# A change to a kernel

A Trainium2 kernel in Tile. Each change is traced through the code before it is run; then its result is given, and at the end why.

## The reference

~~~python
import numpy as np
def setup_inputs():
    batch, length, dim = (32, 4096, 256)
    window_size = 64
    stride = 32
    return {'x': np.random.randn(batch, length, dim).astype(np.float32), 'window_size': window_size, 'stride': stride}
def reference(x: np.ndarray, window_size: int, stride: int) -> np.ndarray:
    batch, length, dim = x.shape
    n_windows = (length - window_size) // stride + 1
    result = np.zeros((batch, n_windows, window_size, dim), dtype=np.float32)
    for i in range(n_windows):
        start = i * stride
        result[:, i] = x[:, start:start + window_size].copy()
    return result
import numpy as _np_drawn
_drawn = setup_inputs
def setup_inputs():
    _np_drawn.random.seed(210685406)
    return _drawn()
~~~

## The kernel

This version passes the check below.

~~~python
from contextlib import ExitStack
import concourse.bass as bass
import concourse.tile as tile
from concourse import mybir
from concourse._compat import with_exitstack
DIRECT, IN, OUT = 32768, 16384, 16384
class Copier:
    def __init__(self, nc, tc, x, out, B, L, D, W, S, n_win):
        assert W == 2 * S and L % S == 0
        self.nc, self.tc, self.x, self.out = nc, tc, x, out
        self.B = B
        self.blk = S * D
        self.nb = L // S
        self.nw = n_win
        self.total = 0
        self.done = tc.alloc_semaphore("done")
    def xap(self, block, dims):
        return bass.AP(self.x.tensor, self.x.offset + block * self.blk, dims)
    def oap(self, elem, dims):
        return bass.AP(self.out.tensor, self.out.offset + elem, dims)
    def count(self, dma):
        dma.then_inc(self.done, 16)
        self.total += 16
    def windows(self, q, b, w0, n, half=None, piece=DIRECT, count=None):
        blk = self.blk
        size = 2 * blk if half is None else blk
        off = blk if half else 0
        (count or self.count)(
            q.dma_start(
                out=self.oap((b * self.nw + w0) * 2 * blk + off, [[2 * blk, n], [1, size]]),
                in_=bass.AP(
                    self.x.tensor,
                    self.x.offset + (b * self.nb + w0) * blk + off,
                    [[blk, n], [1, size]],
                ),
                max_dma_last_dim=piece,
            )
        )
    def load(self, q, t, b):
        return q.dma_start(
            out=t[:, :], in_=self.xap(b * self.nb, [[self.blk, self.nb], [1, self.blk]]),
            max_dma_last_dim=IN,
        )
    def store(self, q, t, b, half, p0=0, n=None):
        blk = self.blk
        n = self.nb if n is None else n
        w = b * self.nw + p0 - half
        return q.dma_start(
            out=self.oap(w * 2 * blk + half * blk, [[2 * blk, n], [1, blk]]),
            in_=t[p0 : p0 + n, :],
            max_dma_last_dim=OUT,
        )
class Staging:
    def __init__(self, c, pool, dtype, batches, bufs):
        self.c, self.batches = c, batches
        self.tiles = [pool.tile([128, c.blk], dtype, name=f"xb{i}") for i in range(bufs)]
        self.loaded = [c.tc.alloc_semaphore(f"loaded{i}") for i in range(bufs)]
        self.stored = [c.tc.alloc_semaphore(f"stored{i}") for i in range(bufs)]
    def load(self, q, g):
        n, i = divmod(g, len(self.tiles))
        if n:
            q.wait_ge(self.stored[i], 32 * n)
        self.c.load(q, self.tiles[i], self.batches[g]).then_inc(self.loaded[i], 16)
    def store(self, q, g):
        n, i = divmod(g, len(self.tiles))
        q.wait_ge(self.loaded[i], 16 * (n + 1))
        if g == len(self.batches) - 1:
            for half, p0, rows in ((0, 0, 112), (0, 112, 15), (1, 1, 15), (1, 16, 112)):
                self.c.count(self.c.store(q, self.tiles[i], self.batches[g], half, p0, rows))
            return
        for half in (0, 1):
            self.c.store(q, self.tiles[i], self.batches[g], half).then_inc(self.stored[i], 16)
    def wait_stored(self, q, g):
        n, i = divmod(g, len(self.tiles))
        q.wait_ge(self.stored[i], 32 * (n + 1))
    def run(self, q):
        bufs = len(self.tiles)
        for first in range(0, len(self.batches), bufs):
            group = range(first, min(first + bufs, len(self.batches)))
            for g in group:
                self.load(q, g)
            for g in group:
                self.store(q, g)
@with_exitstack
def kernel_body(
    ctx: ExitStack,
    tc: tile.TileContext,
    x: bass.AP,
    window_size: bass.AP,
    stride: bass.AP,
    out: bass.AP,
):
    nc = tc.nc
    W, S = int(window_size), int(stride)
    B, L, D = x.shape
    n_win = (L - W) // S + 1
    assert out.shape == (B, n_win, W, D)
    c = Copier(nc, tc, x, out, B, L, D, W, S, n_win)
    staged = [*range(1, B - 3, 3), B - 2, 0]
    direct = [b for b in range(B) if b not in staged]
    pool = ctx.enter_context(tc.tile_pool(name="xb", bufs=1))
    st = Staging(c, pool, x.dtype, staged, 6)
    ring_d, ring_s = nc.sync, nc.scalar
    spilled = staged[:-1]
    waits = {b: [g for g, n in enumerate(spilled) if abs(n - b) == 1] for b in direct}
    per, loads, stores = 6, 6 * 17, 34
    def first(b):
        return 0 if b - 1 not in spilled else 8 if len(waits[b]) == 2 else 15
    def rest_parts(b):
        if len(waits[b]) == 2:
            return [(0, 8), (120, 7)]
        return [(0 if b - 1 in spilled else 112, 15)]
    def stored_turn(b):
        return max(
            [(g // per) * (loads + per * stores) + loads + (g % per + 1) * stores for g in waits[b]],
            default=0,
        )
    with tc.tile_critical():
        st.run(ring_s)
        turns = share = 0
        rests = []
        def rest(slack):
            nonlocal turns
            for b in list(rests):
                if turns >= stored_turn(b) + slack:
                    rests.remove(b)
                    for g in waits[b]:
                        st.wait_stored(ring_d, g)
                    for w, n in rest_parts(b):
                        c.windows(ring_d, b, w, n)
                        turns += 3
        for b in direct:
            for j in range(7):
                at = turns % (loads + per * stores)
                share += 12 if at < loads else 9
                if share >= 12:
                    share -= 12
                    turns += 4
                    c.windows(ring_d, b, first(b) + 16 * j, 16, 0)
                    c.windows(ring_d, b, first(b) + 16 * j, 16, 1)
                else:
                    turns += 3
                    c.windows(ring_d, b, first(b) + 16 * j, 16)
            rests.append(b)
            rest(34)
        rest(-10000)
        ring_d.wait_ge(c.done, c.total)
_INS = ['x', 'window_size', 'stride']
_OUTS = [((32, 127, 64, 256), 'float32')]
_NUMBERS = {'window_size': 64, 'stride': 32}
def kernel(**inputs):
    import numpy as _np
    import concourse.bacc as _bacc
    import concourse.tile as _tile
    from concourse import mybir as _mybir
    from concourse.bass_utils import run_bass_kernel_spmd as _run
    nc = _bacc.Bacc("TRN2", target_bir_lowering=False, num_devices=1)
    arrays, args = {}, []
    for name in _INS:
        if name in _NUMBERS:
            args.append(_NUMBERS[name])
            continue
        a = _np.ascontiguousarray(inputs[name])
        if a.dtype.kind in "iu":
            a = a.astype(_np.int64)
        arrays[f"in_{name}_dram"] = a
        args.append(nc.dram_tensor(f"in_{name}_dram", a.shape, _mybir.dt.from_np(a.dtype), kind="ExternalInput").ap())
    for i, (shape, dtype) in enumerate(_OUTS):
        dt = _mybir.dt.from_np(_np.dtype(dtype))
        args.append(nc.dram_tensor(f"out_{i}_dram", shape, dt, kind="ExternalOutput").ap())
    with _tile.TileContext(nc) as tc:
        kernel_body(tc, *args)
    r = _run(nc, [arrays], core_ids=[0])
    got = tuple(r.results[0][f"out_{i}_dram"] for i in range(len(_OUTS)))
    return got[0]
~~~

## The check

Each version is built for the chip and then run in the instruction-level simulator with its race detector on. The run must end, and the outputs must be finite and agree with the reference within bounds. A version can fail by a data race, a semaphore race, a deadlock, NaN or inf, wrong values, a read of memory that it has not written, or a refusal by the build. The simulator fills memory that was never written with NaN and refuses most reads of bytes that still belong to an earlier tile. Tile gives a tile its slot at its first write; tiles of one tag take their slots in the order in which the code first writes them, while other ready work may be reordered; a deadlock over slots is found when the kernel is built.

## Change 1, to the kernel above

~~~diff
--- before.py
+++ after.py
@@ -4,6 +4,7 @@
 from concourse import mybir
 from concourse._compat import with_exitstack
 DIRECT, IN, OUT = 32768, 16384, 16384
+PIECES = (32768,)
 class Copier:
     def __init__(self, nc, tc, x, out, B, L, D, W, S, n_win):
         assert W == 2 * S and L % S == 0
@@ -14,6 +15,8 @@
         self.nw = n_win
         self.total = 0
         self.done = tc.alloc_semaphore("done")
+        self.last = tc.alloc_semaphore("last")
+        self.last_total = 0
     def xap(self, block, dims):
         return bass.AP(self.x.tensor, self.x.offset + block * self.blk, dims)
     def oap(self, elem, dims):
@@ -21,6 +24,9 @@
     def count(self, dma):
         dma.then_inc(self.done, 16)
         self.total += 16
+    def count_last(self, dma):
+        dma.then_inc(self.last, 16)
+        self.last_total += 16
     def windows(self, q, b, w0, n, half=None, piece=DIRECT, count=None):
         blk = self.blk
         size = 2 * blk if half is None else blk
@@ -66,7 +72,7 @@
         q.wait_ge(self.loaded[i], 16 * (n + 1))
         if g == len(self.batches) - 1:
             for half, p0, rows in ((0, 0, 112), (0, 112, 15), (1, 1, 15), (1, 16, 112)):
-                self.c.count(self.c.store(q, self.tiles[i], self.batches[g], half, p0, rows))
+                self.c.count_last(self.c.store(q, self.tiles[i], self.batches[g], half, p0, rows))
             return
         for half in (0, 1):
             self.c.store(q, self.tiles[i], self.batches[g], half).then_inc(self.stored[i], 16)
@@ -96,7 +102,7 @@
     n_win = (L - W) // S + 1
     assert out.shape == (B, n_win, W, D)
     c = Copier(nc, tc, x, out, B, L, D, W, S, n_win)
-    staged = [*range(1, B - 3, 3), B - 2, 0]
+    staged = [*range(1, B - 3, 3), B - 2]
     direct = [b for b in range(B) if b not in staged]
     pool = ctx.enter_context(tc.tile_pool(name="xb", bufs=1))
     st = Staging(c, pool, x.dtype, staged, 6)
@@ -110,41 +116,44 @@
         if len(waits[b]) == 2:
             return [(0, 8), (120, 7)]
         return [(0 if b - 1 in spilled else 112, 15)]
-    def stored_turn(b):
-        return max(
-            [(g // per) * (loads + per * stores) + loads + (g % per + 1) * stores for g in waits[b]],
-            default=0,
-        )
+    soft = tc.alloc_semaphore("soft")
+    soft_total = 0
+    near = tc.alloc_semaphore("near")
+    def mark(dma):
+        dma.then_inc(near, 16)
+    def count_soft(dma):
+        nonlocal soft_total
+        dma.then_inc(soft, 16)
+        soft_total += 16
     with tc.tile_critical():
         st.run(ring_s)
         turns = share = 0
         rests = []
-        def rest(slack):
-            nonlocal turns
-            for b in list(rests):
-                if turns >= stored_turn(b) + slack:
-                    rests.remove(b)
-                    for g in waits[b]:
-                        st.wait_stored(ring_d, g)
-                    for w, n in rest_parts(b):
-                        c.windows(ring_d, b, w, n)
-                        turns += 3
+        todo = 7 * len(direct)
         for b in direct:
             for j in range(7):
                 at = turns % (loads + per * stores)
-                share += 12 if at < loads else 9
+                share += 9 if at < loads else 3
                 if share >= 12:
                     share -= 12
                     turns += 4
                     c.windows(ring_d, b, first(b) + 16 * j, 16, 0)
-                    c.windows(ring_d, b, first(b) + 16 * j, 16, 1)
+                    c.windows(ring_d, b, first(b) + 16 * j, 16, 1, count=mark if todo == 3 else None)
                 else:
                     turns += 3
-                    c.windows(ring_d, b, first(b) + 16 * j, 16)
+                    c.windows(ring_d, b, first(b) + 16 * j, 16, count=mark if todo == 3 else None)
+                todo -= 1
             rests.append(b)
-            rest(34)
-        rest(-10000)
+        ring_r = nc.gpsimd
+        ring_r.wait_ge(near, 16)
+        for i, b in enumerate(sorted(rests, key=lambda b: max(waits[b], default=0))):
+            for g in waits[b]:
+                st.wait_stored(ring_r, g)
+            for w, n in rest_parts(b):
+                c.windows(ring_r, b, w, n, None, PIECES[i % 1], count_soft)
         ring_d.wait_ge(c.done, c.total)
+        ring_d.wait_ge(soft, soft_total)
+        ring_d.wait_ge(c.last, c.last_total)
 _INS = ['x', 'window_size', 'stride']
 _OUTS = [((32, 127, 64, 256), 'float32')]
 _NUMBERS = {'window_size': 64, 'stride': 32}
~~~

### Trace

1. Hunks, in order.
- `PIECES = (32768,)`: a new constant.
- `Copier.__init__` gains semaphore `last` and counter `last_total`.
- `count_last` increments `last` by 16.
- The final staged batch's four stores move from `done` to `last`.
- `staged` loses batch 0, so its final element becomes B-2 = 30.
- `stored_turn` goes; semaphores `soft` and `near` and helpers `mark` and `count_soft` arrive.
- The direct loop has new share weights (9 and 3), a countdown `todo`, and a `mark` at `todo == 3`.
- `rest` is removed; the rest windows now go out on `nc.gpsimd` after a wait on `near`.
- The end waits cover `done`, `soft` and `last`.

2. The sets. `range(1, 29, 3)` gives 1, 4, ..., 28, ten batches; with 30 there are eleven, g = 0..10. `direct` is 0, 2, 3, 5, 6, ..., 26, 27, 29, 31, which is 21 batches; 11 + 21 = 32. `spilled = staged[:-1]` is now 1..28 by threes, and 30 falls out of it. Question: does 30 still spill into 29 and 31?

3. A full store has n = 128 rows. Half 0 starts at window b*127, so row 127 lands in window 0 of b+1. Half 1 starts at b*127 - 1, so row 0 lands in window 126 of b-1. For g = 10 the test `g == len(self.batches) - 1` holds, and the pieces are half 0 rows 0..111 and 112..126, and half 1 rows 1..15 and 16..127. With `w = b * self.nw + p0 - half` these write windows 0..126 in each half, all inside batch 30. Leaving 30 out of `spilled` therefore matches what it writes.

4. Coverage of direct batches.
- b = 0: neighbour 1 gives `waits[0] = [0]`; `first` is 0 since -1 is not spilled; the loop writes windows 0..111 and the rest is (112, 15), reaching 126. Batch 1's spill into window 126 is overwritten by the rest.
- b = 2: `waits = [0]`, `first` = 15, loop 15..126, rest (0, 15); the spill is window 0.
- b = 15: neighbour 16 gives `waits = [5]`, `first` 0, rest (112, 15).
- b = 29: 28 is g = 9 and 30 is not spilled, so there is one wait, `first` 15, rest (0, 15).
- b = 31: no waits, `first` 0, rest (112, 15), and no spill reaches it.

No batch has two waits now, so the (0, 8), (120, 7) form is never taken. Each output window is written, and loop windows never meet a spilled window.

5. Can a rest be issued before the spill it must overwrite? `st.wait_stored(ring_r, g)` stands before each `c.windows(ring_r, ...)`. For g = 0 it waits `stored[0] >= 32`, and for g = 9 (n = 1, i = 3) `stored[3] >= 64`. Each staged batch but the last adds 16 twice, so 32 needs both full increments. DMAs on one queue complete in no fixed order, so could a later batch's increment fill the 32? The load for g = 6 waits `self.stored[i], 32 * n` = 32, its stores wait for that load, and only then come further increments. The wait at 32 can be met only by g = 0's pair.

6. Slots: six tiles of 8192 fp32, as before. Group 0 is g 0..5 and group 1 is g 6..10 on slots 0..4. Load g = 10 waits `stored[4] >= 32`, and its stores wait `loaded[4] >= 32`. Slot 5 is used once. Tile reuse is ordered by those waits.

7. `near`. `todo` starts at 147 and falls by one per trip, so it equals 3 once, at b = 31, j = 4. Either branch then passes `mark`: the single full-window DMA, or the half 1 DMA of a split. `near` gets exactly 16, and `ring_r.wait_ge(near, 16)` can be met by nothing else. That DMA bypasses `done`; does the end still cover it? gpsimd issues every rest after the wait on `near`, and sync waits for all of `soft`, so it is covered through `soft`. In a split, half 0 still uses `self.count`.

8. Totals at the end. `soft` gets one DMA per direct batch: 21 * 16 = 336, and `soft_total` is read after the loop has filled it. `last` gets 4 * 16 = 64; `st.run` is traced first, so `last_total` is 64 at the wait. `done` now counts only sync DMAs, and `c.total` is read after the last of them. All three waits ask for the whole sum, so partial increments of DMAs in flight cannot satisfy them early.

9. Staged stores that do not count into `done`: each g in 0..9 has a direct neighbour, such as g = 0 in `waits[0]` and g = 9 in `waits[27]` and `waits[29]`. gpsimd waits for all of them before the corresponding soft DMAs, so the end covers them too. Loads are covered by the stores that waited for them.

10. Deadlock? Sync issues direct copies without any wait until the end. Scalar waits only on `loaded` and `stored`, which it feeds earlier in its own stream. gpsimd waits on sync's `near` and scalar's `stored`. Sync's final waits depend on both, and neither depends on those. The graph has no cycle.

11. Python and operands. `windows(ring_r, b, w, n, None, PIECES[i % 1], count_soft)` matches the parameters half, piece, count; `i % 1` is 0, giving 32768. `per`, `loads` and `stores` still exist for `at`; `turns` is local. The Trainium skill's DMA page lists plain DMAs from GpSimd as software-generated and legal, and here there is no cast or transpose. Each rest has 15 rows of 64 KiB, few descriptors. How the builder cuts a 64 KiB row on this queue is not shown.

12. Removed waits: the old sync-side `wait_stored` calls moved with the rest copies to gpsimd. Pacing by turn count is dropped too, which ordered nothing. Rest windows against direct windows are disjoint (0..111 against 112..126, or 15..126 against 0..14), so two queues writing one batch do not overlap.

13. Weighing. No fault was met. The riskiest new access is the gpsimd write of a window that a staged store has dirtied; `st.wait_stored(ring_r, g)` closes it. The remaining doubt is the new queue's handling of large rows in the build. The forecast is that the version should pass.

Verdict before the run: it passes the check (chance of passing: 90 in 100).

### Result

The version passed the check. It also gave the right result on a Trainium2 chip.

## Why change 1 passed

A near version failed with a semaphore race:

~~~text
SemaphoreRace: Pool (I-321) waits for semaphore $100 done >= 3200, which can be met by SP (I-117) (incremented it to 16), SP (I-118) (incremented it to 32), SP (I-119) (incremented it to 48), SP (I-120) (incremented it to 64), SP (I-121) (incremented it to 80), SP (I-122) (incremented it to 96), SP (I-123) (incremented it to 112), SP (I-124) (incremented it to 128), SP (I-125) (incremented it to 144), SP (I-126) (incremented it to 160), SP (I-127) (incremented it to 176), SP (I-128) (incremented it to 192), SP (I-129) (incremented it to 208), SP (I-130) (incremented it to 224), SP (I-131) (incremented it to 240), SP (I-132) (incremented it to 256), SP (I-133) (incremented it to 272), SP (I-1 [cut]
~~~

From that version to this one:

~~~diff
--- before.py
+++ after.py
@@ -119,4 +119,7 @@
     soft = tc.alloc_semaphore("soft")
     soft_total = 0
+    near = tc.alloc_semaphore("near")
+    def mark(dma):
+        dma.then_inc(near, 16)
     def count_soft(dma):
         nonlocal soft_total
@@ -127,19 +130,21 @@
         turns = share = 0
         rests = []
+        todo = 7 * len(direct)
         for b in direct:
             for j in range(7):
                 at = turns % (loads + per * stores)
-                share += 9 if at < loads else 2
+                share += 9 if at < loads else 3
                 if share >= 12:
                     share -= 12
                     turns += 4
                     c.windows(ring_d, b, first(b) + 16 * j, 16, 0)
-                    c.windows(ring_d, b, first(b) + 16 * j, 16, 1)
+                    c.windows(ring_d, b, first(b) + 16 * j, 16, 1, count=mark if todo == 3 else None)
                 else:
                     turns += 3
-                    c.windows(ring_d, b, first(b) + 16 * j, 16)
+                    c.windows(ring_d, b, first(b) + 16 * j, 16, count=mark if todo == 3 else None)
+                todo -= 1
             rests.append(b)
         ring_r = nc.gpsimd
-        ring_r.wait_ge(c.done, c.total - 16 * 3)
+        ring_r.wait_ge(near, 16)
         for i, b in enumerate(sorted(rests, key=lambda b: max(waits[b], default=0))):
             for g in waits[b]:
~~~

The easiest place to break was the Pool queue's starting gate. The near version waited with `ring_r.wait_ge(c.done, c.total - 16 * 3)`. Its message says `done >= 3200` "can be met by" a long list of SP DMAs. By that line `c.total` was 3248, or 203 DMAs of 16, so any mixture of increments adding up to 3200 opens the gate. The Trainium skill's DMA page says completion is not first-in-first-out per issuing engine, so the value does not say which copies have landed. The checker refuses such a wait.

This version gives the gate its own semaphore: `todo` falls from 147, equals 3 in one trip only, and that trip passes `mark`, so `near` receives exactly 16 and `ring_r.wait_ge(near, 16)` asks for all of it. The marked copy leaves `done`, but `near` precedes every `soft` copy, and sync waits for the whole of `soft`.

The data order never rested on the gate: `st.wait_stored(ring_r, g)` places each rest copy after the spill that it overwrites, at 32 or 64, the full sum of that slot so far. The final waits on `done`, `soft` and `last` also ask for whole sums. The rule comes from the message and agrees with that page.

The trace in hindsight. Step 7 decided it: `near` is incremented by one DMA, at `todo == 3`, and waited for in full. Recounted: 21 direct batches times 7 is 147, and the marked trip is b = 31, j = 4. Step 8 adds the point that failed in the near version, that a wait must ask for the whole sum when the increments left out are ordered neither after the wait nor after those it counts; 21 × 16 = 336 and 4 × 16 = 64 hold. Step 5's 32 and 64 are right. Step 13 names the spill overwrite as the riskiest access, which is a real risk and is closed. Step 11 left open how the builder cuts a 64 KiB row on the Pool queue; the passing build and chip run settle that the kernel is accepted and right.

To carry over. When a queue is gated on progress of DMAs from another queue, check whether the wait asks for the full sum of every increment that may be in flight on that semaphore; a threshold short of the total can be met by different completions, unless the increments left out are ordered after the wait or after those it counts, while a semaphore raised by one DMA and waited for in full cannot.
